# A change to a kernel

A Trainium2 kernel in Tile. Each change is traced through the code before it is run; then its result is given, and at the end why.

## The inputs

From the reference program:

~~~python
D_MODEL = 1024
BATCH = 1
SEQ = 1024
DEPTH = 2
DEC_BATCH = 8
DEC_SEQ = 4
PAST_LEN = 8192
PAGE_SIZE = 128
N_MIXERS = 2
GLA_HEADS = 4
GLA_DK = D_MODEL // 2
GLA_DV = D_MODEL
GLA_DK_HEAD = GLA_DK // GLA_HEADS
GLA_DV_HEAD = GLA_DV // GLA_HEADS
GLA_GATE_RANK = 16
GLA_TAU = 16.0
GLA_CHUNK = 64
GLA_IN = 2 * GLA_DK + 2 * GLA_DV + GLA_GATE_RANK
CONV_WIDTH = 3
D_FF = 4 * D_MODEL
N_GLA = (DEPTH + 1) // 2
N_CONV = DEPTH // 2
ALPHA = (2 * DEPTH) ** 0.25
BETA = (8 * DEPTH) ** -0.25
LN_EPS = 1e-5
RMS_EPS = 1e-6
kernel_name = "gla_shortconv_hybrid_step"
_drawn_inputs = setup_inputs
def setup_inputs(seed: int = 0) -> dict:
    key = jax.random.key(seed)
    ks = jax.random.split(key, 20)
    nrm = jax.random.normal
    f32 = jnp.float32
    return {
        "x_prompt": nrm(ks[0], (BATCH, SEQ, D_MODEL), f32),
        "x_sample": nrm(ks[1], (DEC_BATCH, DEC_SEQ, D_MODEL), f32),
        "state_gla": 0.5 * nrm(ks[2], (N_GLA, DEC_BATCH, GLA_HEADS, GLA_DK_HEAD, GLA_DV_HEAD), f32),
        "state_conv": nrm(ks[3], (N_CONV, DEC_BATCH, CONV_WIDTH - 1, D_MODEL), f32),
        "gla_w_in": nrm(ks[4], (N_GLA, D_MODEL, GLA_IN), f32) * D_MODEL ** -0.5,
        "gla_w_gate_up": nrm(ks[5], (N_GLA, GLA_GATE_RANK, GLA_DK), f32) * GLA_GATE_RANK ** -0.5,
        "gla_b_gate": 0.1 * nrm(ks[6], (N_GLA, GLA_DK), f32),
        "gla_norm_g": 1.0 + 0.01 * nrm(ks[7], (N_GLA, GLA_HEADS, GLA_DV_HEAD), f32),
        "gla_w_o": nrm(ks[8], (N_GLA, GLA_DV, D_MODEL), f32) * (GLA_DV ** -0.5 * BETA),
        "conv_w_in": nrm(ks[9], (N_CONV, D_MODEL, 3 * D_MODEL), f32) * D_MODEL ** -0.5,
        "conv_w_conv": nrm(ks[10], (N_CONV, CONV_WIDTH, D_MODEL), f32) * CONV_WIDTH ** -0.5,
        "conv_w_out": nrm(ks[11], (N_CONV, D_MODEL, D_MODEL), f32) * (D_MODEL ** -0.5 * BETA),
        "mlp_w_up": nrm(ks[12], (DEPTH, D_MODEL, D_FF), f32) * D_MODEL ** -0.5,
        "mlp_w_down": nrm(ks[13], (DEPTH, D_FF, D_MODEL), f32) * (D_FF ** -0.5 * BETA),
        "ln1_g": 1.0 + 0.01 * nrm(ks[14], (DEPTH, D_MODEL), f32),
        "ln1_b": 0.01 * nrm(ks[15], (DEPTH, D_MODEL), f32),
        "ln2_g": 1.0 + 0.01 * nrm(ks[16], (DEPTH, D_MODEL), f32),
        "ln2_b": 0.01 * nrm(ks[17], (DEPTH, D_MODEL), f32),
    }
def setup_inputs(seed=0):
    import zlib
    import numpy as np
    out = dict(_drawn_inputs(seed))
    spreads = {}
    factors = {'gla_norm_g': 25.161, 'ln1_g': 3.602, 'ln1_b': 3.472, 'ln2_g': 3.824, 'ln2_b': 10.027}
    for name, (base, spread) in spreads.items():
        noise = np.random.default_rng([zlib.crc32(name.encode()), seed]).standard_normal(out[name].shape)
        drawn = base * np.exp(spread * noise) if base else spread * noise
        out[name] = __import__('jax').numpy.asarray(drawn.astype(out[name].dtype))
    for name, factor in factors.items():
        out[name] = (out[name] * factor).astype(out[name].dtype)
    return out
~~~

## The kernel

This version passes the check below. Parts that the changes do not touch are left out, as marked.

~~~python
import math
from contextlib import ExitStack
import concourse.bass as bass
import concourse.tile as tile
from concourse import mybir
from concourse.masks import make_identity
from concourse._compat import with_exitstack
F32 = mybir.dt.float32
F32R = mybir.dt.float32r
U8 = mybir.dt.uint8
AF = mybir.ActivationFunctionType
ALU = mybir.AluOpType
PSUM = bass.MemoryType.PSUM
P = 128
D = 1024
KC = D // P
# ... lines 17 to 20 left out
NTOK = SEQ + NS
TGS = [(0, 384), (384, 384), (768, 288)]
TT = [(t * P, P) for t in range(8)] + [(SEQ, NS)]
H = 4
DK = 128
DV = 256
# ... lines 27 to 29 left out
DFF = 4096
ALPHA = 4 ** 0.25
LN_EPS = 1e-5
RMS_EPS = 1e-6
RINGW = 384
NRING = 8
KB = 1
PE_GHZ = 2.24
WARM = 8
D_VAR, D_RSTD, D_FIN = 6000, 500, 1000
NW = 4
# ... lines 41 to 46 stand in the diff
UP = (1, 2, 5, 6, 3, 7, 4)
DOWN = (7, 1, 6, 4, 2, 5, 3)
def f32(ap):
    return ap.bitcast(F32)
@with_exitstack
def hybrid_step(ctx, tc, x_prompt, x_sample, state_gla, state_conv, gla_w_in, gla_w_gate_up, gla_b_gate,
                gla_norm_g, gla_w_o, conv_w_in, conv_w_conv, conv_w_out, mlp_w_up, mlp_w_down,
                ln1_g, ln1_b, ln2_g, ln2_b,
                y_prompt, y_sample, gla_p, gla_s, conv_p, conv_s):
    nc = tc.nc
    V, A, G, PE = nc.vector, nc.scalar, nc.gpsimd, nc.tensor
    count = [0]
    const = ctx.enter_context(tc.tile_pool(name="const", bufs=1))
# ... lines 60 to 66 stand in the diff
    small = glac.enter_context(tc.tile_pool(name="small", bufs=2))
    def nm(s):
        count[0] += 1
        return f"{s}{count[0]}"
    def ps():
        return psp.tile([P, 512], F32, tag="ps", name=nm("ps"))
    def ring():
        return ringp.tile([P, RINGW], F32, tag="ring", name=nm("ring"))
    def raw():
        return rawp.tile([P, D], F32, tag="raw", name=nm("raw"))
    identity = const.tile([P, 144], F32, name="identity")
    ident = identity[:, :P]
    cbuf = const.tile([P, 384], F32, name="cbuf")
    make_identity(nc, ident)
    eps = const.tile([P, 2], F32, name="eps")
    epst = {e: eps[:, i:i + 1] for i, e in enumerate((LN_EPS, RMS_EPS))}
# ... lines 83 to 88 left out
    XH = [gx.tile([P, KC, n], F32R, name=f"XH{i}") for i, (_, n) in enumerate(TGS)]
    XL = [gx.tile([P, KC, n], F32R, name=f"XL{i}") for i, (_, n) in enumerate(TGS)]
    xs = gx.tile([P, KC, NS], F32, name="xs")
    zflat = zp.tile([P, KC * NTOK], F32, name="Z")
    Z = zflat.rearrange("p (k n) -> p k n", n=NTOK)
    ACC = [Z[:, :, t0:t0 + n] for t0, n in TGS]
    gconst = glac.enter_context(tc.tile_pool(name="gconst", bufs=1))
# ... lines 96 to 109 left out
    V.tensor_tensor(mask_sf.rearrange("p (s l) -> p s l", l=LSEQ),
                    mask_f[:NS, :NS].rearrange("p (s l) -> p s l", l=LSEQ),
                    blk.unsqueeze(2).to_broadcast([NS, NSEQ, LSEQ]), op=ALU.mult)
# ... lines 113 to 139 left out
    def add(src, shape, centered=False):
        units.append((src, shape, centered))
    for h in range(H):
        for base in (0, 512):
            add(wi[:, :, base + h * DK:base + (h + 1) * DK], [KC, P])
        for half in range(2):
            add(wi[:, half * 4:half * 4 + 4, 1024 + h * DV:1024 + (h + 1) * DV], [4, DV])
        for m in range(2):
            c0 = 2048 + h * DV + m * P
            add(wi[:, :, c0:c0 + P], [KC, P])
        for m in range(2):
            r0 = h * DV + m * P
            add(gla_w_o[0, r0:r0 + P, :], [KC, P], True)
# ... lines 153 to 155 left out
    def issue():
        if issued[0] >= len(units):
            return
        src, shape, centered = units[issued[0]]
        r = raw()
        rv = r.rearrange("p (a b) -> p a b", b=shape[1])
        if len(src.shape) == 2:
            src = src.rearrange("p (a b) -> p a b", b=shape[1])
        nc.sync.dma_start(rv, src)
        if shape == [4, DV]:
            raw_v.append(rv)
        hi = wp.tile([P, D], F32R, tag="whi", name=nm("whi"))
        lo = wp.tile([P, D], F32R, tag="wlo", name=nm("wlo"))
        if centered:
            mean = small.tile([P, 1], F32, tag="wmean", name=nm("wmean"))
            A.activation(hi, r, AF.Identity, accum_out=mean)
            V.tensor_scalar(mean, mean, -1.0 / D, None, op0=ALU.mult)
            A.activation(hi, r, AF.Identity, bias=mean)
            V.scalar_tensor_tensor(lo, r, mean, f32(hi), op0=ALU.add, op1=ALU.subtract)
        else:
            A.copy(hi, r)
            V.tensor_sub(lo, r, f32(hi))
        issued[0] += 1
        ready.append((hi.rearrange("p (a b) -> p a b", b=shape[1]), lo.rearrange("p (a b) -> p a b", b=shape[1])))
    def take():
        return ready.pop(0)
    clock = [0.0]
    later = []
    def cost(n, passes):
        clock[0] += passes * (n / PE_GHZ + 3.0)
    def after(key, *steps):
        later.append([clock[0] + steps[0][0], key, list(steps)])
    def run_one(chain):
        chain[2].pop(0)[1]()
# ... lines 190 to 193 left out
    def tick():
        for chain in list(later):
            while chain[2] and chain[0] <= clock[0]:
                run_one(chain)
    def need(key):
        for chain in list(later):
            while chain[1] == key and chain[2]:
                run_one(chain)
    def mm(out, w, x, start=True, stop=True):
        PE.matmul(out, w, x, start=start, stop=stop)
        cost(out.shape[-1], 4)
    def mm3(out, wh, wl, xh, xl, first, last):
        PE.matmul(out, wh, xh, start=first, stop=False)
        PE.matmul(out, wh, xl, start=False, stop=False)
        PE.matmul(out, wl, xh, start=False, stop=last)
        cost(out.shape[-1], 3)
    def proj(unit, tg):
        wh, wl = unit
        n = TGS[tg][1]
        need(("x", tg))
        acc = ps()
        for k in range(KC):
            mm3(acc[:, :n], wh[:, k, :], wl[:, k, :], XH[tg][:, k, :], XL[tg][:, k, :], k == 0, k == KC - 1)
        tick()
        return acc
    def accumulate(us, hs, tg, first=False, last=None):
        n = TGS[tg][1]
        z = ACC[tg]
        while last is not None and tg in waiting:
            need(("centered", waiting[0]))
        sums = [None, None]
        nl = normed(tg) if last is not None else 0
        for m in range(KC):
# ... lines 227 to 234 stand in the diff
                V.tensor_add(z[:, m, :], z[:, m, :], acc[:, :n])
            if nl:
                sq = ring()
                A.activation(sq[:, :nl], z[:, m, :nl], AF.Square)
                e = 0 if m in (5, 7) else 1
                if sums[e] is None:
                    sums[e] = sq
                else:
                    (V, G)[e].tensor_add(sums[e][:, :nl], sums[e][:, :nl], sq[:, :nl])
            tick()
        if nl:
            layer_norm(tg, sums, *last)
    def normed(tg):
        return max(0, min(TGS[tg][1], TH - TGS[tg][0]))
    table = [None]
    def explog():
        if table[0] != "explog":
            tc.keep_in_program_order(A.preload_act_table_set("natural_log_exp_and_others"))
            table[0] = "explog"
    def rstd_of(var_ps, n, eps, scale=1.0, out=None):
        y = ring()
        explog()
        A.activation(y[:, :n], var_ps[:, :n], AF.Ln, scale=scale, bias=epst[eps])
        v = ring()
        V.tensor_scalar(v[:, :n], var_ps[:, :n], scale, eps, op0=ALU.mult, op1=ALU.add)
        A.activation(y[:, :n], y[:, :n], AF.Exp, scale=-0.5)
        t = ring()
        V.tensor_mul(t[:, :n], y[:, :n], y[:, :n])
        V.scalar_tensor_tensor(t[:, :n], t[:, :n], -0.5, v[:, :n], op0=ALU.mult, op1=ALU.mult)
        out = y if out is None else out
        V.scalar_tensor_tensor(out[:, :n], t[:, :n], 1.5, y[:, :n], op0=ALU.add, op1=ALU.mult)
        return out
    def mean_over(src, n):
        hi = ringp.tile([P, RINGW], F32R, tag="ring", name=nm("ring"))
        lo = ringp.tile([P, RINGW], F32R, tag="ring", name=nm("ring"))
        V.tensor_copy(hi[:, :n], src[:, :n])
        V.tensor_sub(lo[:, :n], src[:, :n], f32(hi[:, :n]))
        def product():
            out = ps()
            PE.matmul(out[:, :n], ones_r, hi[:, :n], start=True, stop=False)
            PE.matmul(out[:, :n], ones_r, lo[:, :n], start=False, stop=True)
            cost(n, 2)
            return out
        return product
    def layer_norm(tg, sums, pg, pb):
        n = normed(tg)
        z = ACC[tg][:, :, :n]
        box = {}
        def split():
            V.tensor_add(sums[0][:, :n], sums[0][:, :n], sums[1][:, :n])
            box["mean"] = mean_over(sums[0], n)
        def var():
# ... lines 287 to 303 stand in the diff
        if len(waiting) == 1:
            center_next()
    def center_next():
        tg = waiting[0]
        n = TGS[tg][1]
        z = ACC[tg]
        box = {}
        def total():
            need(("x", tg))
            s = box["s"] = cbuf
            G.tensor_add(s[:, :n], z[:, 0, :], z[:, 1, :])
            for k in range(2, KC):
                G.tensor_add(s[:, :n], s[:, :n], z[:, k, :])
        def split():
            box["mean"] = mean_over(box["s"], n)
        def mean():
            box["mu"] = box["mean"]()
        def less(k):
            pair = z[:, k:k + 2, :]
            V.tensor_tensor(pair, pair, box["mu"][:, :n].unsqueeze(1).to_broadcast([P, 2, n]), op=ALU.subtract)
        def done():
            waiting.pop(0)
            if waiting:
                center_next()
        after(("centered", tg), (1000, total), (9000, split), (1500, mean), (500, lambda: less(0)),
              *[(1000, lambda k=k: less(k)) for k in range(2, KC, 2)], (0, done))
    staged = []
    def load_x(t):
# ... lines 332 to 335 left out
        else:
            xr = raw()
            nc.sync.dma_start(xr[:tn, :], x_sample.rearrange("s l d -> (s l) d"))
        staged.append(xr)
    def transpose_x(t):
        t0, tn = TT[t]
        tg, off = t // 3, (t % 3) * P
        for kk in range(0, KC, 4):
            pt = ps().rearrange("p (k t) -> p k t", t=P)
            for k in range(4):
                PE.transpose(pt[:, k, :tn], staged[t][:tn, (kk + k) * P:(kk + k + 1) * P], ident[:tn, :tn])
            hi = XH[tg][:, kk:kk + 4, off:off + tn]
            A.copy(hi, pt[:, :, :tn])
            V.tensor_sub(XL[tg][:, kk:kk + 4, off:off + tn], pt[:, :, :tn], f32(hi))
    start = ctx.enter_context(ExitStack())
    start.enter_context(tc.manual_schedule(engines={mybir.EngineType.PE, mybir.EngineType.Activation,
                                                    mybir.EngineType.DVE}))
    wgl = ring()[:, :KC * RANK].rearrange("p (k r) -> p k r", r=RANK)
    idle = ps()
    for _ in range(WARM):
        PE.matmul(idle[:, :P], ones_d, ones_d, start=True, stop=True)
# ... lines 357 to 368 left out
    pqk = [proj(uqk[0], 0)]
    for t in range(3, 6):
        transpose_x(t)
    wg2 = ringp.tile([P, RINGW], F32R, tag="ring", name="wg2")[:, :KC * 2 * RANK].rearrange("p (k r) -> p k r", k=KC)
    V.tensor_copy(wg2[:, :, 0:RANK], wgl)
    V.tensor_sub(wg2[:, :, RANK:], wgl, f32(wg2[:, :, 0:RANK]))
    pqk.append(proj(uqk[1], 0))
    for t in range(6, 9):
        transpose_x(t)
    par_rows = raw()
# ... lines 379 to 385 left out
    col = {}
# ... lines 387 to 392 left out
        col[name] = row
        row += r
    par = const.tile([P, row], F32, name="par")
# ... lines 396 to 399 left out
    with tc.tile_pool(name="gp", bufs=3) as gp:
        def gt(tag, shape, bufs=3, dt=F32):
# ... lines 402 to 404 left out
        def low_rank(tg):
            n = TGS[tg][1]
            pg = ps()
# ... lines 408 to 411 left out
            V.tensor_copy(gl[tg][0:32, :], pg[:32, :n])
            V.tensor_sub(gl[tg][32:64, :], pg[:32, :n], f32(gl[tg][0:32, :]))
            A.copy(gl[tg][64:96, :], f32(gl[tg][0:32, :]))
        def gate(h, tg):
            n = TGS[tg][1]
            zp = ps()
            PE.matmul(zp[:, :n], w_gate[:, h * DK:(h + 1) * DK], gl[tg], start=True, stop=True)
            cost(n, 1)
            bias = par[:, col["b_gate"] + h:col["b_gate"] + h + 1]
            a = ring()
            explog()
            A.activation(a[:, :n], zp[:, :n], AF.Abs, bias=bias)
            mn = ring()
            V.tensor_scalar(mn[:, :n], zp[:, :n], bias, 0.0, op0=ALU.add, op1=ALU.min)
            A.activation(a[:, :n], a[:, :n], AF.Exp, scale=-1.0)
            A.activation(a[:, :n], a[:, :n], AF.Ln, bias=1.0)
            V.tensor_sub(mn[:, :n], mn[:, :n], a[:, :n])
            b = gt("b", [P, 384])
            for s0, s1, c in segments(tg):
                r0 = 0 if c == CH else 384
                V.tensor_tensor_scan(b[:, s0:s1], reset[:, r0:r0 + s1 - s0], mn[:, s0:s1], 0.0, op0=ALU.mult,
                                     op1=ALU.add)
            return b
        def queries_keys(h, tg, b, uq, uk, dec):
            n = TGS[tg][1]
            pq = pqk.pop(0) if pqk else proj(uq, tg)
            eb = ring()
            explog()
            A.activation(eb[:, :n], b[:, :n], AF.Exp, scale=1.0 / TAU)
            enb = ring()
            A.activation(enb[:, :n], b[:, :n], AF.Exp, scale=-1.0 / TAU)
            ekl = ring()
            last = gt("last", [P, 6], 2)
            d0 = tg * 6
            for s0, s1, c in segments(tg):
# ... lines 447 to 451 left out
                if c == CH:
                    ends = last[:, 0:nch]
                    V.tensor_copy(ends, b3[:, :, c - 1])
                    e2 = ends.rearrange("p (t c) -> p t c", c=2)
                    V.tensor_tensor(e2[:, :, 0], e2[:, :, 0], e2[:, :, 1], op=ALU.add)
                V.tensor_tensor(ekl[:, s0:s1].rearrange("p (c t) -> p c t", t=c),
                                ends.unsqueeze(2).to_broadcast([P, nch, c]), b3, op=ALU.subtract)
            A.activation(ekl[:, :n], ekl[:, :n], AF.Exp, scale=1.0 / TAU)
            q_ = gt("g", [P, 384], 9)
            V.scalar_tensor_tensor(q_[:, :n], pq[:, :n], DK ** -0.5, eb[:, :n], op0=ALU.mult, op1=ALU.mult)
            pk = pqk.pop(0) if pqk else proj(uk, tg)
# ... lines 463 to 472 left out
            V.tensor_tensor(qx[:, :nt * P].rearrange("p (c t) -> p c t", t=CH),
                            q_[:, :nt * P].rearrange("p (c t) -> p c t", t=CH),
                            fac[:, :2 * nt].unsqueeze(2).to_broadcast([P, 2 * nt, CH]), op=ALU.mult)
            return q_, k_, kk_, qx
        def rms(h, tg, o):
            n = TGS[tg][1]
# ... lines 479 to 482 left out
                A.activation(box["b"][:, :n], o[:, 1, :n], AF.Square)
                (V if tg == 2 else G).tensor_add(box["a"][:, :n], box["a"][:, :n], box["b"][:, :n])
            def split():
                box["mean"] = mean_over(box["a"], n)
            def var():
                box["var"] = box["mean"]()
            def norm():
                rstd = rstd_of(box["var"], n, RMS_EPS, D // DV)
                for m in range(2):
                    ncol = col["norm_g"] + h * 2 + m
# ... lines 493 to 501 stand in the diff
            sr = ring()
            A.activation(sr[:, :n], pr[:, :n], AF.Silu)
# ... lines 504 to 510 stand in the diff
        def core(h, qkk, uv, dec, o):
            state = {"S": None}
            dec2 = gt("dec2", [P, 8], 2)
            d3 = dec[:, 0:16].rearrange("p (t c) -> p t c", c=2)
            V.tensor_tensor(dec2, d3[:, :, 0], d3[:, :, 1], op=ALU.mult)
            def early(t):
                tg, off, tn = t // 3, (t % 3) * P, TT[t][1]
                sl = slice(off, off + tn)
                q_, k_, kk_, qx = qkk[tg]
                pk2 = ps()
                if t < 8:
                    PE.transpose(pk2[:, :P], kk_[:, sl], ident)
# ... lines 523 to 525 left out
                else:
                    kk4 = ring()[:, :P]
                    V.tensor_copy(kk4.rearrange("p (g t) -> p g t", g=4),
                                  kk_[:, sl].unsqueeze(1).to_broadcast([P, 4, NS]))
                    PE.transpose(pk2[:, :P], kk4, ident)
                    k2t = ring()[:, :2 * P]
                    for j in range(2):
                        V.tensor_scalar(k2t[:, j * P:(j + 1) * P], pk2[:, :P], seq[:, j:j + 1], None, op0=ALU.mult)
                psc = ps()
                mm(psc[:tn, :tn], k_[:, sl], q_[:, sl])
                if t < 8:
                    st = sT[t % 2]
                    V.copy_predicated(st, mask_p, psc[:, :P])
                    px = ps()
                    mm(px[:, :CH], k_[:, sl], qx[:, off + CH:off + P])
                    A.copy(st[0:CH, CH:P], px[:CH, :CH])
# ... lines 542 to 545 left out
            def sample_values():
                pv = ps()
                for half in range(2):
                    w = raw_v.pop(0)
                    for g in range(4):
                        PE.matmul(pv[g * NS:(g + 1) * NS, :DV], xs[:, half * 4 + g, :], w[:, g, :], start=half == 0,
                                  stop=half == 1)
                cost(DV, 8)
                v4 = gt("v4", [P, DV], 1)
                A.copy(v4, pv[:, :DV])
                return v4
            def values(t):
                tg, off, tn = t // 3, (t % 3) * P, TT[t][1]
                sl = slice(off, off + tn)
                pv = ps()
                if t == 8:
                    mm(pv[:NS, :DV], rep4, v4)
                else:
                    for k in range(KC):
                        wh, wl = uv[k // 4]
                        mm3(pv[:tn, :DV], XH[tg][:, k, sl], XL[tg][:, k, sl], wh[:, k % 4, :], wl[:, k % 4, :], k == 0,
                            k == KC - 1)
                vt = gt("vt", [P, DV], 2)
                if t == 8:
                    for g in range(4):
                        (V.tensor_copy, A.copy)[g % 2](vt[g * NS:(g + 1) * NS, :], pv[:NS, :DV])
                else:
                    A.copy(vt[:tn, :], pv[:tn, :DV])
                tick()
                return vt
            def chunks(t, k2t, st, vt):
                tg, off = t // 3, (t % 3) * P
                qx = qkk[tg][3]
                pkv = ps()
# ... lines 580 to 584 left out
                po = [ps(), ps()]
                for m in range(2):
                    mm(po[m][:, :P], vt[:, m * P:(m + 1) * P], st, stop=S is None)
                    if S is not None:
                        mm(po[m][:, :P], S[:, m * P:(m + 1) * P], qx[:, off:off + P], start=False)
                Sn = gt("S", [P, DV], 2)
                if S is None:
# ... lines 592 to 597 left out
            def sample(k2t, st, vt):
# ... lines 599 to 612 left out
                def outputs():
                    x = box.pop()
                    po = ps()
                    for m in range(2):
                        ms = slice(m * P, (m + 1) * P)
# ... lines 618 to 621 left out
                    after(("states",), (STEP, products), *[(STEP, lambda j=j: state(j)) for j in range(2)])
                def products():
                    box.extend(ps() for _ in range(4))
# ... lines 625 to 628 left out
                def state(j):
                    for g in range(4):
                        S = s0[j][:, g, :]
                        V.scalar_tensor_tensor(S, S, dec[:, 16 + 4 * j + g:17 + 4 * j + g],
                                               box[g][:, j * DV:(j + 1) * DV], op0=ALU.mult, op1=ALU.add)
                    nc.gpsimd.dma_start(gla_s[0, 4 * j:4 * j + 4, h].rearrange("s p v -> p s v"), s0[j])
                after(("sample",), (0, inter), (2000, outputs))
# ... lines 636 to 641 left out
            for t in range(9):
                if t == 5:
                    for half in range(2):
                        s0.append(raw().rearrange("p (s v) -> p s v", v=DV))
# ... lines 646 to 662 left out
        for tg in range(3):
            low_rank(tg)
        bs = [gate(0, tg) for tg in range(2)]
        start.close()
        held = None
        edge = ctx.enter_context(ExitStack())
        for h in range(H):
# ... lines 670 to 672 left out
            for tg in range(3):
                qkk.append(queries_keys(h, tg, bs[tg], uq, uk, dec))
                if tg == 0 and held is not None:
                    held()
                if (h, tg) == (0, 1):
                    bs.append(gate(0, 2))
            if h == 0:
# ... lines 680 to 682 left out
                for tg, (t0, n) in enumerate(TGS):
                    for k in range(KC):
                        G.tensor_add(ACC[tg][:, k, :], f32(XH[tg][:, k, :]), f32(XL[tg][:, k, :]))
# ... lines 686 to 691 left out
            ur = [take(), take()]
            uo = [take(), take()]
            last = h == H - 1
            hs = []
            def out(tg, hs=hs, uo=uo, h=h, last=last):
                accumulate(uo, hs[tg], tg, first=h == 0, last=(col["ln1g"], col["ln1b"]) if last else None)
                if tg == 2:
                    issue()
                    issue()
            for tg in range(3):
# ... lines 702 to 707 stand in the diff
                    issue()
                if not last:
                    if tg > 0:
                        out(tg - 1)
# ... lines 712 to 730 stand in the diff
    z2 = work.tile([P, KC * NTOK], F32, name="Z2")
    Z2 = z2.rearrange("p (k n) -> p k n", n=NTOK)
    SB = work.tile([P, NB, 512], F32, name="SB")
    cst = cbuf[:, 0:KC * 16].rearrange("p (j s) -> p j s", s=16)
    cnew = cbuf[:, KC * 16:KC * 34].rearrange("p (j s) -> p j s", s=18)
    HQ = {}
    def quads(p_, *qs):
        for q in qs:
            HQ[q] = [p_.tile([P, TH], F32, name=nm(f"H{q}_")) for s in range(NB)]
    quads(hp, 11, 22)
    quads(htop, 21, 12)
# ... lines 742 to 757 stand in the diff
        w = src.shape[-1]
        A.copy(hi[:, :w], src)
        V.tensor_sub(lo[:, :w], src, f32(hi[:, :w]))
        return hi, lo
    def load(queue, dst, src, **kw):
        if len(src.shape) == 3:
            dst = dst.rearrange("p (a b) -> p a b", b=src.shape[2])
        queue.dma_start(dst, src, **kw)
    def tq(t, i, j, k):
        return t[:, i * 4 + k, j * TH:(j + 1) * TH]
    def product(out, wh, wl, bh, bl, first, last, tiles=(0, 1), at=0, nt=NT, parts=(0, 1, 2)):
        for i, (w, b) in ((i, ((wh, bh), (wh, bl), (wl, bh))[i]) for i in parts):
            for n in tiles:
                c = at + n * 512
                PE.matmul(out[:, c:c + nt], w, b[:, n * nt:(n + 1) * nt], start=first and i == 0,
                          stop=last and i == parts[-1])
                cost(nt, 1)
    class Unit:
        def __init__(self, quad, plan, slot, *where, own=None):
            kind, self.blocks, self.leads = plan
            self.quad, self.slot, self.where = quad, slot, where or ("w", 3)
            self.sums = kind != "raw"
# ... lines 780 to 784 left out
            self.issued, self.parts, self.dst = 0, None, own
        def ready(self):
            return self.behind is None or self.behind.parts is not None
        def issue(self):
            i, b = self.issued, self.blocks[self.issued]
            self.issued += 1
            if self.dst is None:
                self.dst = SB[:, self.slot, :] if self.sums else wt()
            if b == "SB":
                self.reads.issue_all()
            src = SB[:, self.slot, :] if b == "SB" else self.quad(b)
            if i == 0 and self.fresh:
                load(nc.sync, self.dst, src)
            else:
                load(nc.gpsimd, self.dst, src, accum_op=ALU.add)
        def issue_all(self):
            while self.issued < len(self.blocks):
                self.issue()
        def split(self):
            self.issue_all()
# ... lines 805 to 810 stand in the diff
        s, v, y, t = (room[:, i, :] for i in range(4))
        box = {}
        def square(k):
            if k == 0:
                V.memset(t[:, 0:P], 1.0 / D)
                A.activation(s, z[:, 0, :], AF.Square)
            else:
                sq = tt()
                A.activation(sq, z[:, k, :], AF.Square)
                V.tensor_add(s, s, sq)
        def var():
            pv = box["var"] = ps2()
            for n in range(2):
                mm(pv[:, n * 512:n * 512 + NT], t[:, 0:P], s[:, n * NT:(n + 1) * NT])
        def rstd_():
            p = cols(box["var"])
            V.tensor_scalar(two(v), p, LN_EPS, None, op0=ALU.add)
            A.activation(two(y), p, AF.Ln, bias=epst[LN_EPS])
            A.activation(y, y, AF.Exp, scale=-0.5)
            V.tensor_mul(t, y, y)
            V.scalar_tensor_tensor(t, t, -0.5, v, op0=ALU.mult, op1=ALU.mult)
            V.scalar_tensor_tensor(y, t, 1.5, y, op0=ALU.add, op1=ALU.mult)
        def finish(zk, k, *rs):
            for c, r in rs:
                V.tensor_mul(zk[:, c], zk[:, c], r)
            g, b = (par[:, col[c] + k:col[c] + k + 1] for c in ("ln1g", "ln1b"))
            if k % 2:
                A.activation(zk, zk, AF.Identity, scale=g, bias=b)
            else:
                V.tensor_scalar(zk, zk, g, b, op0=ALU.mult, op1=ALU.add)
        def first(k):
            finish(Z[:, k, 0:TH], k, (slice(0, 384), cbuf), (slice(384, TH), identity))
            if k == KC - 1:
                make_identity(nc, ident)
        def second(k):
            finish(z[:, k, :], k, (slice(0, TH), y))
        after(("x", 1), *[(100, lambda k=k: first(k)) for k in range(4, KC)])
        after(("x", 2), (3000, lambda: square(0)), *[(100 * (k % 2), lambda k=k: square(k)) for k in range(1, KC)],
              (100, var), (100, rstd_),
              *[(100 * (k not in (3, 5)), lambda k=k: second(k)) for k in range(KC)])
    in_sb = {}
    ONE, TWO, SUM, ON1, ON2 = (11000,), (15000, 9000), (21000, 14000), (12000,), (17000, 9000)
    WUP = {1: ("raw", (11,), ONE), 2: ("raw", (12,), ONE), 5: ("sum", (21, 22), SUM), 6: ("on", (11,), ON1),
           3: ("on", (12,), ON1), 7: ("sum", (11, 21), SUM), 4: ("raw", (22,), ONE)}
    WDOWN = {7: ("raw", (11, 21), TWO), 1: ("raw", (11,), ONE), 6: ("raw", (11, "SB"), TWO), 4: ("raw", (22,), ONE),
             2: ("raw", (12,), ONE), 5: ("on", (), ()), 3: ("on", (11, 12), ON2)}
    EARLY = ("sum", (21, 22), SUM)
    OWN = ("raw", ("SB", 11, 12), (64000, 54000, 48000))
    steps = []
    def step(prep, work_, done, n=0, units=()):
        steps.append((prep, work_, done, n * 122, units))
    def hook(fn):
        step(None, None, fn)
    def up(x, pairs, relu):
        def blocks(prod, box):
            if prod == 1:
                return [split(tq(x, 0, 0, k), TH, "b", 5) for k in range(4)]
            if prod == 2:
                return [split(tq(x, 1, 0, k), TH, "b", 5) for k in range(4)]
            if prod == 3:
                return [split(tq(x, 1, 1, k), TH, "b", 5) for k in range(4)]
            out = []
            for k in range(4):
# ... lines 874 to 888 left out
                out.append(split(t, TH, "b", 5))
            return out
        def done(prod, s, acc):
            h11, h12, h21, h22 = (two(HQ[q][s]) for q in (11, 12, 21, 22))
            p = cols(acc)
            def final(h, sign):
                if relu:
                    A.activation(h, h, AF.Relu, scale=sign)
                    A.activation(h, h, AF.Square)
            if prod == 1:
                A.copy(h11, p)
                A.copy(h21, p)
            elif prod == 2:
                V.tensor_add(h11, h11, p)
                final(h11, 1.0)
            elif prod == 5:
                A.copy(h12, p)
                A.copy(h22, p)
            elif prod == 6:
                V.tensor_sub(h21, h21, p)
                V.tensor_add(h12, h12, h21)
            elif prod == 3:
                V.tensor_add(h12, h12, p)
                final(h12, 1.0)
            elif prod == 7:
                V.tensor_add(h21, h21, p)
                V.tensor_add(h22, h22, h21)
                final(h22, -1.0)
            else:
                V.tensor_add(h21, h21, p)
                if relu:
                    V.scalar_tensor_tensor(h21, h21, 0.0, h21, op0=ALU.min, op1=ALU.mult)
        box = {}
        for prod in UP:
            for i, (s, quad) in enumerate(pairs):
# ... lines 924 to 931 stand in the diff
                            need(("x", 1))
                        if prod == 5:
                            need(("ln", 1))
                            need(("x", 2))
                        box["b"] = blocks(prod, box)
                    b2["b"] = box["b"]
                def work_(b2=b2, early=(prod, i) == (1, 0)):
                    acc = b2["acc"] = ps2()
                    wh, wl = b2["w"]
                    for parts in ((0,), (2,), (1,)) if early else ((0, 1, 2),):
                        for k in range(4):
                            bh, bl = b2["b"][k]
                            product(acc, wh[:, k * P:(k + 1) * P], wl[:, k * P:(k + 1) * P], bh, bl, k == 0,
                                    k == 3 and 1 in parts, parts=parts)
                step(prep, work_, lambda prod=prod, s=s, b2=b2: done(prod, s, b2["acc"]), 24, (u,))
            if prod in hooks:
                hook(hooks.pop(prod))
    hooks = {}
    def down(z, pairs, last, final=False):
        def block(prod, s, part=slice(0, TH)):
            h11, h12, h21, h22 = (HQ[q][s] for q in (11, 12, 21, 22))
            src = {7: h12, 1: h11, 6: h11, 4: h12, 2: h21, 5: h11, 3: h22}[prod]
            if prod == 7:
                V.tensor_sub(h12, h22, h12)
            elif prod == 6:
                V.tensor_add(h11, h11, h12)
            elif prod == 4:
                V.tensor_sub(h12, h11, h21)
            out = split(src[:, part], TH, "b", 5)
# ... lines 961 to 963 left out
        def done(prod, m, acc):
# ... lines 965 to 973 left out
            elif prod == 1:
                A.copy(r, p)
                V.tensor_add(z11, z11, p)
            elif prod == 6:
# ... lines 978 to 981 left out
            elif prod == 4:
                V.tensor_sub(z21, z21, p)
            elif prod == 2:
                V.tensor_add(z11, z11, p)
            elif prod == 5:
# ... lines 987 to 990 left out
        parts = ((0, LAST), (LAST, TH)) if final else ((0, NT), (NT, TH))
        def done_part(prod, j, n, acc):
            lo, hi = parts[n]
            p = acc.rearrange("p (a b) -> p a b", b=512)[:, :, 0:hi - lo]
            z12, z22 = (z[:, i * 4 + 2 * j:i * 4 + 2 * j + 2, TH + lo:TH + hi] for i in range(2))
# ... lines 996 to 998 left out
        box = {}
        n = len(pairs)
        groups = [[i] for i in range(n - 2)] + [[n - 2, n - 1]]
        def down_units(prod, g, *where):
            if last and final and prod == 3:
# ... lines 1004 to 1006 left out
        for prod in DOWN[:5] if last else DOWN:
            accs = {}
            for g in groups:
                b2 = {}
# ... lines 1011 to 1022 left out
                def finish(prod=prod, g=g, accs=accs):
                    if n - 1 in g:
                        for m in range(4):
                            done(prod, m, accs[m])
# ... lines 1027 to 1032 left out
        for prod in DOWN[5:]:
            ws = {}
            for t in range(2):
                accs = {}
                for g in groups:
                    b2 = {}
# ... lines 1039 to 1056 left out
                    def finish(prod=prod, t=t, g=g, accs=accs):
                        if n - 1 in g:
                            for j in range(2):
                                done_part(prod, j, t, accs[j])
# ... lines 1061 to 1068 left out
    def rstd(pt, tn, p_):
# ... lines 1070 to 1077 left out
        A.activation(y, y, AF.Exp, scale=-0.5)
        V.tensor_scalar(v, mv[:tn, 1:2], LN_EPS, -0.5, op0=ALU.add, op1=ALU.mult)
        V.tensor_mul(a, y, y)
        V.tensor_scalar(a, a, v, 1.5, op0=ALU.mult, op1=ALU.add)
# ... lines 1082 to 1158 left out
    def conv(x, z):
# ... lines 1160 to 1163 left out
        def taps(row, j, cg, hh, bg, sign):
# ... lines 1165 to 1171 left out
            def add(o, i, k):
# ... lines 1173 to 1220 left out
    def conv_out(z):
        ln = col["ln1g"] + KC, col["ln1b"] + KC
        wbox = []
        for t in range(2):
            for mg in range(2):
                ws = {}
                for n in range(1 + t):
                    accs = {}
                    for k in range(KC):
                        b2, us = {}, []
# ... lines 1231 to 1251 left out
                        def finish(t=t, mg=mg, n=n, k=k, accs=accs):
                            if k < KC - 1:
                                return
                            for i, acc in accs.items():
                                if t == 0:
                                    zi = two(tq(z, mg, 0, i))
                                else:
                                    zi = z[:, mg * 4 + 2 * i:mg * 4 + 2 * i + 2, TH + n * NT:TH + (n + 1) * NT]
                                V.tensor_add(zi, zi, cols(acc))
                        step(prep, work_, finish, 12 if t else 24, us)
                    if (t, mg) == (0, 0):
                        hook(states)
                    elif (t, mg) == (0, 1):
                        hook(lambda: norm(z, 0, (0, 1, 2, 3, 4), *ln))
                    elif (t, mg) == (1, 1):
                        hook(lambda n=n: norm(z, 1, ((0, 1), (2, 3, 4))[n], *ln))
    def states_in():
        pc = ps2()
        for half in range(2):
            r = wt()
            hs = slice(half * 512, half * 512 + 512)
            nc.sync.dma_start(r[:2 * NSEQ, :], state_conv[0].rearrange("s w d -> (s w) d")[:, hs])
            for j in range(4):
                c = (half * 4 + j) * 16
                PE.transpose(pc[:, c:c + 16], r[:16, j * P:(j + 1) * P], ident[:16, :16])
        V.tensor_copy(cst, pc[:, :KC * 16].rearrange("p (j s) -> p j s", s=16))
    def states():
        for half in range(2):
            pc, cout = ps2(), wt()
            for j in range(4):
                PE.transpose(pc[:18, j * P:(j + 1) * P], cnew[:, half * 4 + j, :], ident)
            A.copy(cout[:18, :], pc[:18, 0:512])
            hs = slice(half * 512, half * 512 + 512)
            nc.gpsimd.dma_start(conv_p[0, 0][:, hs], cout[0:2, :])
            nc.gpsimd.dma_start(conv_s[0].rearrange("s w d -> (s w) d")[:, hs], cout[2:18, :])
# ... lines 1287 to 1289 left out
    def ending():
        room = big().rearrange("p a b -> p (a b)")
        end.extend(room[:, i * D:(i + 1) * D] for i in range(2))
        for i, src in enumerate((ln2_g, ln2_b)):
            nc.gpsimd.dma_start(end[i], src[1:2, :].to_broadcast([P, D]))
        rows_later((0, 1, 2, 3), 6000)
    def rows_later(tiles, each):
        for i, t in enumerate(tiles):
            box = []
            after(("end",), (500 + i * each, lambda t=t, box=box: box.extend(rows_out(t))),
                  (9000, lambda box=box: box[0]()), (9000, lambda box=box: box[1]()))
    def rows_out(t):
        t0, tn = ROWS[t]
        pt = turned(Z2, t0, tn)
        mean, r, _ = rstd(pt, tn, work)
# ... lines 1305 to 1310 left out
        for i in range(2):
            cs = slice(i * 512, i * 512 + 512)
            V.scalar_tensor_tensor(yt[:tn, cs], pt[:tn, cs], mean, end[0][:tn, cs], op0=ALU.subtract, op1=ALU.mult)
            if t >= 7:
                V.scalar_tensor_tensor(yt[:tn, cs], yt[:tn, cs], r, end[1][:tn, cs], op0=ALU.mult, op1=ALU.add)
# ... lines 1316 to 1318 left out
        return (lambda: nc.gpsimd.dma_start(yt[:tn, :], end[1][:tn, :], accum_op=ALU.add),
                lambda: store(slice(0, D)))
    last_tokens()
    mlp(0, Z, Z2)
    conv(Z2, Z)
    mlp(1, Z, Z2)
    todo = [prep for prep, *_ in steps if prep is not None]
    at, dmas = 0, []
    for *_, ns, units in steps:
        for u in units:
            dmas += [(at - lead, u) for lead in u.leads]
        at += ns
    dmas.sort(key=lambda d: d[0])
    n_ready = n_run = at = 0
    def queues():
        stack = ExitStack()
# ... lines 1335 to 1340 stand in the diff
                todo[n_ready]()
                n_ready += 1
            for d in [d for d in dmas if d[0] <= at + ns and d[1].ready()]:
                dmas.remove(d)
                if d[1].issued < len(d[1].blocks):
                    d[1].issue()
            work_()
            n_run += 1
        at += ns
        done()
        tick()
        if n_run == NB:
            order_.close()
            edge.close()
            order_ = queues()
    order_.close()
    need(("end",))
# ... lines 1358 to 1364 left out
def kernel(**inputs):
# ... lines 1366 to 1370 left out
    for name in _INS:
        a = _np.ascontiguousarray(inputs[name])
        arrays[f"in_{name}"] = a
        args.append(nc.dram_tensor(f"in_{name}", a.shape, mybir.dt.from_np(a.dtype), kind="ExternalInput").ap())
    for i, (shape, dtype) in enumerate(_OUTS):
        dt = mybir.dt.from_np(_np.dtype(dtype))
        args.append(nc.dram_tensor(f"out_{i}", shape, dt, kind="ExternalOutput").ap())
# ... lines 1378 to 1380 left out
    return tuple(r.results[0][f"out_{i}"] for i in range(len(_OUTS)))
~~~

## The check

Each version is built for the chip and then run in the instruction-level simulator with its race detector on. The run must end, and the outputs must be finite and agree with the reference within bounds. A version can fail by a data race, a semaphore race, a deadlock, NaN or inf, wrong values, a read of memory that it has not written, or a refusal by the build. The simulator fills memory that was never written with NaN and refuses most reads of bytes that still belong to an earlier tile. Tile gives a tile its slot at its first write; tiles of one tag take their slots in the order in which the code first writes them, while other ready work may be reordered; a deadlock over slots is found when the kernel is built. The race detector takes semaphore waits and drains, with what follows from them, as order. Queue order serves between TensorE's matmuls and transposes, except in the row-tile case below; on another engine it does not order a compute instruction's write after an earlier compute instruction's read, whatever the distance. It also counts as data races, when nothing orders them, two engines on one PSUM bank and 32-partition quadrant, reads included; two matmuls from different row tiles of one tiling mode into one bank and quadrant; and two Pool instructions in which different Q7 cores both read or both write the same 16 partitions, the cores being counted from each operand's start partition. A wait on an engine's compute instruction covers its earlier compute instructions. Most reads of SBUF or PSUM bytes last written under another tensor's name are refused, padding included.

## Change 1, to the kernel above

~~~diff
--- before.py
+++ after.py
@@ -41,6 +41,7 @@
 STEP = 800
 NT = 264
 LAST = 272
+FIRST = (0, 1, 2, 3, 4, 5, 6, 7)
 TH = 2 * NT
 NB = 8
 AHEAD = 2
@@ -60,7 +61,8 @@
     zp = ctx.enter_context(tc.tile_pool(name="zp", bufs=1))
     glac = ctx.enter_context(ExitStack())
     gx = glac.enter_context(tc.tile_pool(name="gx", bufs=1))
-    psp = glac.enter_context(tc.tile_pool(name="psp", bufs=8, space=PSUM))
+    banks = ctx.enter_context(ExitStack())
+    psp = banks.enter_context(tc.tile_pool(name="psp", bufs=8, space=PSUM))
     rawp = glac.enter_context(tc.tile_pool(name="rawp", bufs=3))
     wp = glac.enter_context(tc.tile_pool(name="wp", bufs=NW))
     ringp = glac.enter_context(tc.tile_pool(name="ringp", bufs=NRING))
@@ -227,8 +229,6 @@
             acc = ps()
             for i, ((wh, wl), (hh, hl)) in enumerate(zip(us, hs)):
                 mm3(acc[:, :n], wh[:, m, :], wl[:, m, :], hh, hl, i == 0, i == len(us) - 1)
-            if last is not None and (tg, m) == (2, 0):
-                tick()
             if first:
                 V.scalar_tensor_tensor(z[:, m, :], z[:, m, :], ALPHA, acc[:, :n], op0=ALU.mult, op1=ALU.add)
             else:
@@ -287,17 +287,20 @@
             box["var"] = box["mean"]()
         def rstd():
             box["rstd"] = rstd_of(box["var"], n, LN_EPS, out=identity if tg else cbuf)
-        def finish(k):
-            pair = z[:, k:k + 2, :]
-            V.tensor_tensor(pair, pair, box["rstd"][:, :n].unsqueeze(1).to_broadcast([P, 2, n]), op=ALU.mult)
-            for i in (k, k + 1):
-                g, b = par[:, pg + i:pg + i + 1], par[:, pb + i:pb + i + 1]
-                if i == k:
-                    A.activation(z[:, i, :], z[:, i, :], AF.Identity, scale=g, bias=b)
-                else:
-                    V.tensor_scalar(z[:, i, :], z[:, i, :], g, b, op0=ALU.mult, op1=ALU.add)
-        d_var, d_rstd, d_fin = (1500, 100, 0) if tg else (D_VAR - 1500, D_RSTD, D_FIN)
-        after(("x", tg), (1500, split), (d_var, var), (d_rstd, rstd), *[(d_fin, lambda k=k: finish(k)) for k in range(0, 4, 2)])
+        after(("x", tg), (1500, split), (1500 if tg else D_VAR - 1500, var), (D_RSTD, rstd))
+    def normed_pair(tg, k):
+        n = normed(tg)
+        z, y = ACC[tg][:, :, :n], (cbuf, identity)[tg]
+        pair = z[:, k:k + 2, :]
+        def times():
+            V.tensor_tensor(pair, pair, y[:, :n].unsqueeze(1).to_broadcast([P, 2, n]), op=ALU.mult)
+        def affine(E, i):
+            g, b = (par[:, col[c] + i:col[c] + i + 1] for c in ("ln1g", "ln1b"))
+            if E is A:
+                A.activation(z[:, i, :], z[:, i, :], AF.Identity, scale=g, bias=b)
+            else:
+                V.tensor_scalar(z[:, i, :], z[:, i, :], g, b, op0=ALU.mult, op1=ALU.add)
+        return times, lambda: affine(A, k), lambda: affine(V, k + 1)
     waiting = []
     def center(tg):
         waiting.append(tg)
@@ -493,9 +496,9 @@
                     V.scalar_tensor_tensor(o[:, m, :n], o[:, m, :n], par[:, ncol:ncol + 1], rstd[:, :n],
                                            op0=ALU.mult, op1=ALU.mult)
             after(("rms", tg), (300, squares), (1500, split), (1500, var), (500, norm))
-        def gated(tg, m, ur, o):
+        def gated(tg, m, ur, o, pr=None, E=A):
             n = TGS[tg][1]
-            pr = proj(ur, tg)
+            pr = proj(ur, tg) if pr is None else pr
             if tg == 2:
                 need(("sample",))
             need(("rms", tg))
@@ -504,7 +507,7 @@
             table[0] = "silu"
             V.tensor_mul(sr[:, :n], o[:, m, :n], sr[:, :n])
             hh = gt("g", [P, 384], 9, F32R)
-            A.copy(hh[:, :n], sr[:, :n])
+            (A.copy if E is A else V.tensor_copy)(hh[:, :n], sr[:, :n])
             hl = gt("g", [P, 384], 9, F32R)
             V.tensor_sub(hl[:, :n], sr[:, :n], f32(hh[:, :n]))
             return hh[:, :n], hl[:, :n]
@@ -702,6 +705,7 @@
                 if last and tg == 2:
                     out(0)
                     out(1)
+                    break
                 hs.append([gated(tg, m, ur[m], o[tg]) for m in range(2)])
                 if tg == 2:
                     issue()
@@ -712,19 +716,42 @@
                     if tg == 0:
                         bs = []
                     bs.append(gate(h + 1, tg))
-            if last:
-                edge.enter_context(tc.manual_schedule(engines={mybir.EngineType.DVE, mybir.EngineType.Activation}))
-                out(2)
-            else:
+            if not last:
                 held = lambda out=out: out(2)
-    explog()
-    for tg in range(2):
-        need(("x", tg))
+        edge.enter_context(tc.manual_schedule(engines={mybir.EngineType.DVE, mybir.EngineType.Activation}))
+        n2 = TGS[2][1]
+        pr = proj(ur[0], 2)
+        need(("x", 0))
+        hs.append([gated(2, 0, ur[0], o[2], pr)])
+        pairs0 = [normed_pair(0, k) for k in (0, 2)]
+        for f in pairs0[0]:
+            f()
+        pr = proj(ur[1], 2)
+        hs[2].append(gated(2, 1, ur[1], o[2], pr, V))
+        for f in pairs0[1][:1]:
+            f()
+        need(("x", 1))
+        accs = [None] * KC
+        parts2 = list(zip(uo, hs[2]))
+        for ms in ((0, 1, 2), *[(m,) for m in range(3, KC)]):
+            for i, ((wh, wl), (hh, hl)) in enumerate(parts2):
+                for m in ms:
+                    if i == 0:
+                        accs[m] = ps()
+                    PE.matmul(accs[m][:, :n2], wh[:, m, :], hh, start=i == 0, stop=False)
+                    PE.matmul(accs[m][:, :n2], wl[:, m, :], hh, start=False, stop=False)
+                    PE.matmul(accs[m][:, :n2], wh[:, m, :], hl, start=False, stop=i == 1)
+                    cost(n2, 3)
+        for f in pairs0[1][1:]:
+            f()
+        def add_out(m):
+            V.tensor_add(ACC[2][:, m, :], ACC[2][:, m, :], accs[m][:, :n2])
     glac.close()
     def pool(name, **kw):
         return tc.tile_pool(name=name, bufs=1, reuse_waits="tile", **kw)
+    ops = ctx.enter_context(pool("ops"))
     work = ctx.enter_context(pool("work"))
-    psq = ctx.enter_context(pool("psq", space=PSUM))
+    psq = []
     hp = ctx.enter_context(pool("hp"))
     top = ctx.enter_context(ExitStack())
     htop = top.enter_context(pool("htop"))
@@ -742,16 +769,16 @@
     def two(ap):
         return ap.rearrange("p (a b) -> p a b", b=NT)
     def ps2():
-        return psq.tile([P, 1024], F32, tag="ps2", bufs=4, name=nm("pq"))
+        return psq[0].tile([P, 1024], F32, tag="ps2", bufs=4, name=nm("pq"))
     def cols(ps_):
         return ps_.rearrange("p (a b) -> p a b", b=512)[:, :, 0:NT]
     def wt():
-        return work.tile([P, 512], F32, tag="raw", bufs=6, name=nm("raw"))
+        return ops.tile([P, 512], F32, tag="raw", bufs=6, name=nm("raw"))
     def tt():
         return work.tile([P, TH], F32, tag="tt", bufs=2, name=nm("tt"))
     def big():
         return work.tile([P, 4, TH], F32, tag="big", bufs=1, name=nm("big"))
-    def split(src, n, tag, bufs, p_=work):
+    def split(src, n, tag, bufs, p_=ops):
         p_ = p_[0] if isinstance(p_, list) else p_
         hi = p_.tile([P, n], F32R, tag=tag + "h", bufs=bufs, name=nm(tag + "h"))
         lo = p_.tile([P, n], F32R, tag=tag + "l", bufs=bufs, name=nm(tag + "l"))
@@ -805,6 +832,42 @@
             dst = SB[:, self.slot, :] if self.dst is None else self.dst
             self.parts = split(dst, 512, *self.where)
             return self.parts
+    def border(u):
+        nonlocal given
+        u.issue_all()
+        w = [ops.tile([P, 512], F32R, tag=t, bufs=3, name=nm(t)) for t in ("wh", "wl")]
+        b = [[], []]
+        def high(k):
+            t = ops.tile([P, TH], F32R, tag="bh", bufs=5, name=nm("bh"))
+            A.copy(t, Z[:, k, 0:TH])
+            b[0].append(t)
+        def low(k):
+            t = ops.tile([P, TH], F32R, tag="bl", bufs=5, name=nm("bl"))
+            V.tensor_sub(t, Z[:, k, 0:TH], f32(b[0][k]))
+            b[1].append(t)
+        (times, even, odd), (times2, even2, odd2) = (normed_pair(1, k) for k in (0, 2))
+        A.copy(w[0], u.dst)
+        times()
+        even()
+        high(0)
+        odd()
+        times2()
+        even2()
+        odd2()
+        for m in FIRST[:2]:
+            add_out(m)
+        V.tensor_sub(w[1], u.dst, f32(w[0]))
+        for k in range(1, 4):
+            high(k)
+            low(k - 1)
+        low(3)
+        for m in FIRST[2:]:
+            add_out(m)
+        banks.close()
+        psq.append(ctx.enter_context(pool("psq", space=PSUM)))
+        u.parts = tuple(w)
+        given = list(zip(*b))
+    given = None
     def last_tokens():
         z = Z[:, :, TH:2 * TH]
         room = big()
@@ -924,8 +987,10 @@
                 b2 = {}
                 u = Unit(quad, WUP[prod], s)
                 def prep(prod=prod, i=i, u=u, b2=b2):
-                    b2["w"] = u.split()
-                    if i == 0:
+                    b2["w"] = u.parts or u.split()
+                    if i == 0 and u.parts and given and "b" not in box:
+                        box["b"] = given
+                    elif i == 0:
                         if prod == 1:
                             need(("ln", 0))
                         if prod == 2:
@@ -1335,6 +1400,7 @@
         stack.enter_context(tc.manual_schedule(engines={nc.sync.engine, nc.gpsimd.engine}))
         return stack
     order_ = queues()
+    border(steps[0][4][0])
     for _, work_, done, ns, _ in steps:
         if work_ is not None:
             while n_ready < min(len(todo), n_run + 1 + AHEAD):
~~~

### Trace

1. The diff, hunk by hunk.
 - `FIRST` is a new index tuple 0..7.
 - `psp` (8 PSUM banks) moves from `glac` to a new stack `banks`.
 - `accumulate` loses a `tick()` at (2, 0).
 - `layer_norm` loses its `finish` steps. `normed_pair` provides them as closures over `cbuf`/`identity`, `par` and `Z`.
 - `gated` takes an optional `pr` and engine `E` for the `hh` copy.
 - The last head breaks at `tg == 2`. Its gating and output product are written out with `accs[0..7]` in eight `ps()` tiles. `add_out` is deferred, and `explog()` and the need loop go.
 - A pool `ops` takes tags `raw`, `wh/wl`, `bh/bl` from `work`. `psq` becomes a list filled later.
 - `border(u)` makes the first weight split, the four activation splits, the eight `add_out`, the PSUM switch, and sets `given`.
 - `prep` in `up` takes `u.parts` and `given`.
 - `border(steps[0][4][0])` runs before the step loop.

2. `psp` banks. `pr` for m=0, the variance product of ("x", 0), `pr` for m=1 and the variance product of ("x", 1) all have their readers written before `accs[m] = ps()`. Eight accumulators then take eight banks, and nothing printed calls `ps()` after them before `banks.close()`. `psq` uses 4 tiles of 1024 fp32, which is 4 x 2 banks = 8. They open after all eight `add_out` reads, so the new matmuls have tracked readers to wait for.

3. Could a pending chain still call `ps()` after the close? The head-3 "sample" chain runs inter, then outputs, then the "states" steps 800 ns apart. Between `core` and the border lie four `proj` ticks of about 4186 ns each (3 x 8 x (384/2.24 + 3)) and sixteen ticks of `out(0)` and `out(1)` at about 1045 ns each. Twenty ticks outnumber the five steps. Both ("x", 0) and ("x", 1) are forced by `need`. This closes.

4. The removed wait `while last is not None and tg in waiting` covered tg 2 as well. One centering chain lasts about 17 us of clock, so three take 51 us. One head's twelve projections alone cost about 46 us, and three more heads follow head 0. The tg 2 chain therefore ends by ticks long before `add_out`, if `center` is called beside the head-0 additions. The call itself is in lines left out.

5. Accumulation flags. For m in (0, 1, 2), then singly 3..7: i=0 issues `start=True` once, followed by five products with `start=False`; the third product of i=1 has `stop=True`. The terms are wh·hh, wl·hh and wh·hl, the same set as `mm3`. Each m has its own bank. The Trainium skill's PSUM page says that `first_mm` clears the bits of the whole bank over the written quadrants, so one group per bank loses nothing.

6. Normalisation. tg 0 covers columns 0:384 with `cbuf`. tg 1 covers 144 columns (528 - 384) with `identity`. Pairs (0,1) and (2,3) of tg 0 are multiplied and scaled before `glac.close()`. Those of tg 1 are done in `border` by times, even, odd, times2, even2, odd2. `high(0)` follows `even()`, and `high(1..3)` follow `odd2()`. `first(k)` for k=4..7 and the rebuild of `identity` sit in a chain that only `tick` or `need` runs, and `border` has neither. Closed.

7. `gated` with `V.tensor_copy` into an F32R tile writes SBUF from SBUF, the same kind of write as the `hi` copy of `mean_over`. The "g" tag has 9 slots. `hs[0]` and `hs[1]` hold 8 and are read by `out(0)` and `out(1)` before `hs[2]` needs its last ones. Closed.

8. The first step: `border` sets `u.parts = tuple(w)` and `given = list(zip(*b))`, four pairs (bh, bl). These hold `Z[:, k, 0:TH]`, which equals `tq(x, 0, 0, k)` for x = Z, product 1. The first `prep` finds `u.parts` set and `"b" not in box`, so `box["b"] = given`. This use is right.

9. Is that branch limited to the first unit? The line before it is `b2["w"] = u.parts or u.split()`. `Unit.split` ends in `self.parts = split(dst, 512, *self.where)` and `return self.parts`. Therefore `u.parts` is a non-empty tuple for every unit once this line has run, and the test `u.parts` rejects nothing. `given` is assigned `None` once before `border` runs and is never cleared afterwards. Only `"b" not in box` is left to discriminate.

10. `box = {}` stands in `up`, before `for prod in UP`. Within one call, product 1 sets it and products 2, 5, 6, 3, 7, 4 take the `elif`. A second call of `up` has a fresh, empty box. The program runs `mlp(0, Z, Z2)` and `mlp(1, Z, Z2)`; `up` with its `relu` branch serves the MLP. The mlp body is left out, but two layers give at least two calls. Sizes suggest two per layer: `NB` = 8 blocks of 128 features in two halves is 2048 of `DFF` = 4096. So the first prep of a later call takes `box["b"] = given` instead of new splits.

11. What does that read meet? `given` holds four `bh` and four `bl` tiles, and each tag has `bufs=5`. Product 2 of the first call makes four more tiles per tag through `split(..., "b", 5)`. The first takes the fifth slot; the second needs a slot of a `given` tile. A tile's release depends on all its accessors, and those now include the product-1 matmuls of the later `up` call.

12. Can those late matmuls run first? They write a `ps2` tile, and that tag has 4 buffers first written in code order. Every `ps2` tile of product 2 and everything after precedes them, and product 2's matmuls read the `bh`/`bl` tiles that wait for the slot. The wait closes on itself: product 2's second block waits for the release of `given`, which waits for the later call's matmul, which waits for product 2's accumulators. No spare slot breaks it, since 4 + 4 is more than 5. Scheduling freedom elsewhere does not help.

13. Had the tiles been released earlier, the late matmuls would read bytes of other blocks, and in layer 1 the values would be layer 0's in any case. The slot cycle comes first because it arises at the build.

14. Remaining places. `nonlocal given` is legal, because `given` is bound in the enclosing function. `steps[0][4][0]` needs the first step to carry a unit, and the lines deciding it are left out. Closing `psp` after SBUF pools that opened later concerns another memory; the printed lines do not show a rule against it. Moving tags from `work` to `ops` keeps the same shapes and buffer counts.

15. Ranking. The reuse of `given` by every later `up` call is certain on any schedule. It should appear first as a slot deadlock on `bh`/`bl` while the kernel is built. A refused stale-tile read is the second possibility, and wrong values the third. The forecast is a deadlock.

Verdict before the run: it deadlocks (chance of passing: 4 in 100).

### Result

The version deadlocked.

~~~text
DeadlockException: Deadlock detected!
Tile bh1231_6072 (needed by I-6074, InstTensorCopy from kernel.py::786) is waiting for a slot of tag 'bh' of pool 'ops' (bufs=5); all of that tag's slots are held by bh1183_5784, bh1184_5793, bh1186_5797, bh1188_5801, bh1229_6068.
Tile raw1258_6277 (needed by I-6278, InstDMACopy from kernel.py::792) is waiting for a slot of tag 'raw' of pool 'ops' (bufs=6); all of that tag's slots are held by raw1224_6032, raw1237_6084, raw1242_6120, raw1246_6163, raw1250_6200, raw1254_6237.
If the tiles on a line above must be live at the same time, raise bufs= for their tag or give some of them another tag.
  line 1444, in kernel: with tile.TileContext(nc) as tc:
~~~

## Trying a fix

Steps 9 to 12 found it. `bh1183`, `bh1184`, `bh1186` and `bh1188` are the four of `border`; `bh1229` and the waiting `bh1231` are a later block set's first two. `raw1258` likely only queues behind this. The hand-over must be limited to the unit given to `border`.

~~~diff
--- before.py
+++ after.py
@@ -989,5 +989,5 @@
                 def prep(prod=prod, i=i, u=u, b2=b2):
                     b2["w"] = u.parts or u.split()
-                    if i == 0 and u.parts and given and "b" not in box:
+                    if i == 0 and u is steps[0][4][0]:
                         box["b"] = given
                     elif i == 0:
~~~

Only the first step's unit now takes `given`; later calls of `up` make their own splits, so four `bh` and four `bl` tiles lose their late readers and free their slots after the first call's product 1. The patch adds no tile. The risk is a fault in the new gating, the PSUM switch or the order of `border` that the deadlock hid; the trace found none in the printed lines. Chance of passing: 84 in 100.

The patched version passed the check.

The patched version passed, so limiting the hand-over is enough under this check; it was not run on a chip. The patch cures the fault and gives up no part of the change: the first call still takes `given`. The forecast's "adds no tile" is false: later calls now make their own `bh` and `bl` tiles, with `bufs=5` unchanged. The patch leaves the tag `raw` and its `bufs=6` as they were and the build then succeeds, so the wait of `raw1258` was no separate fault. Clearing `given` at its first use should also serve, since a later call would then take the `elif`.

## Why change 1 failed

Tile releases the slot of a tile only after every instruction that accesses the tile. The message names the four tiles of `border` among the holders of all five slots that `bufs=5` gives. The change gave those four tiles readers in later `up` calls. Before the change, the first prep of every `up` call split its own input, so a block set had readers in one call alone and its slots could turn over.

On a chip. The build stops while the instructions are being ordered, so no program exists and nothing reaches a chip.

The trace in hindsight. The forecast was right, and the patched version passed. Steps 9 to 12 decided it.

Step 3: "four `proj` ticks" and "Twenty ticks" leave out the two `proj(ur[...], 2)` calls; there are six and 22. Step 4: for "about 17 us" and "51 us" the printed delays add up to 15000 ns, and 45000 ns for three chains; what the wait for the next tick adds depends on left-out lines. The wait called removed still stands in `accumulate`; only tg 2 of the last head now bypasses it. Step 9: "Only `"b" not in box` is left" omits `i == 0`.

Step 10's two calls per layer is a guess; steps 4 and 14 rest partly on left-out lines. Step 12's closing through `ps2` is not in the message. The patched version settles the doubts of steps 3, 4 and 14 under this check.

To carry over. When a change hands precomputed tiles to a routine that is called more than once, check that the handover is limited to the one use it was made for, and that its guard as a whole is false at every other use. Otherwise a late reader keeps the tiles' slots, and the build deadlocks when tiles of the same tag that must come before that reader find no free slot.
